# A change to a kernel

A Trainium2 kernel in raw Bass. Each change is traced through the code before it is run; then its result is given, and at the end why.

## The inputs

From the reference program:

~~~python
D_MODEL = 1024
BATCH = 1
SEQ = 1024
DEPTH = 1
DEC_BATCH = 8
DEC_SEQ = 4
PAST_LEN = 4096
PAGE_SIZE = 128
POOL_WINDOWS = (2, 4, 8, 16)
N_POOL_GROUPS = len(POOL_WINDOWS)
POOL_WIDTH = D_MODEL // 2
POOL_GROUP = POOL_WIDTH // N_POOL_GROUPS
POOL_HIST = max(POOL_WINDOWS) - 1
ATTN_GROUPS = ((128, 1), (512, 4), (2048, 16))
N_ATTN_GROUPS = len(ATTN_GROUPS)
HEAD_DIM = 64
HEADS_PER_GROUP = D_MODEL // 256
GROUP_WIDTH = HEADS_PER_GROUP * HEAD_DIM
ROPE_THETA = 10000.0
QB = 128
D_FF = 11 * D_MODEL // 4
CONV_W = 3
RMS_EPS = 1e-6
GATE_OFF = POOL_WIDTH + 3 * N_ATTN_GROUPS * GROUP_WIDTH
IN_WIDTH = GATE_OFF + 2 * D_MODEL
kernel_name = 'hybrid_pool_dilated_attn_convffn_step'
_drawn_inputs = setup_inputs
def setup_inputs(seed: int = 0) -> dict:
    key = jax.random.key(seed)
    ks = iter(jax.random.split(key, 32))
    def nrm(shape, scale):
        return scale * jax.random.normal(next(ks), shape, jnp.float32)
    wb = [min(w, PAST_LEN) for w, _ in ATTN_GROUPS]
    kvs = (DEPTH, DEC_BATCH)
    hd = (HEADS_PER_GROUP, HEAD_DIM)
    return {
        'x_prompt': nrm((BATCH, SEQ, D_MODEL), 1.0),
        'x_sample': nrm((DEC_BATCH, DEC_SEQ, D_MODEL), 1.0),
        'state_pool': nrm((DEPTH, DEC_BATCH, POOL_HIST, POOL_WIDTH), 1.0),
        'cache_k_w128': nrm(kvs + (wb[0],) + hd, 1.0),
        'cache_v_w128': nrm(kvs + (wb[0],) + hd, 1.0),
        'cache_k_w512': nrm(kvs + (wb[1],) + hd, 1.0),
        'cache_v_w512': nrm(kvs + (wb[1],) + hd, 1.0),
        'cache_k_w2048': nrm(kvs + (wb[2],) + hd, 1.0),
        'cache_v_w2048': nrm(kvs + (wb[2],) + hd, 1.0),
        'state_ffn_conv': nrm((DEPTH, DEC_BATCH, CONV_W - 1, 2 * D_FF), 1.0),
        'norm_mix_pre': 1.0 + nrm((DEPTH, D_MODEL), 0.05),
        'norm_mix_post': 1.0 + nrm((DEPTH, D_MODEL), 0.05),
        'norm_ffn_pre': 1.0 + nrm((DEPTH, D_MODEL), 0.05),
        'norm_ffn_post': 1.0 + nrm((DEPTH, D_MODEL), 0.05),
        'w_in': nrm((DEPTH, D_MODEL, IN_WIDTH), D_MODEL ** -0.5),
        'b_gate': nrm((DEPTH, 2 * D_MODEL), 0.1),
        'pool_w': nrm((DEPTH, N_POOL_GROUPS, POOL_GROUP, POOL_GROUP), POOL_GROUP ** -0.5),
        'pool_scale': 1.0 + nrm((DEPTH, POOL_WIDTH), 0.1),
        'w_branch_pool': nrm((DEPTH, POOL_WIDTH, D_MODEL), POOL_WIDTH ** -0.5),
        'w_branch_attn': nrm((DEPTH, GROUP_WIDTH, D_MODEL), GROUP_WIDTH ** -0.5),
        'w_out': nrm((DEPTH, D_MODEL, D_MODEL), D_MODEL ** -0.5),
        'ffn_w_up': nrm((DEPTH, D_MODEL, 2 * D_FF), D_MODEL ** -0.5),
        'ffn_conv_w': nrm((DEPTH, CONV_W, 2 * D_FF), CONV_W ** -0.5),
        'ffn_conv_b': nrm((DEPTH, 2 * D_FF), 0.02),
        'ffn_w_down': nrm((DEPTH, D_FF, D_MODEL), D_FF ** -0.5),
    }
def setup_inputs(seed=0):
    import zlib
    import numpy as np
    out = dict(_drawn_inputs(seed))
    spreads = {}
    factors = {'ffn_conv_b': 3.542}
    for name, (base, spread) in spreads.items():
        noise = np.random.default_rng([zlib.crc32(name.encode()), seed]).standard_normal(out[name].shape)
        drawn = base * np.exp(spread * noise) if base else spread * noise
        out[name] = __import__('jax').numpy.asarray(drawn.astype(out[name].dtype))
    for name, factor in factors.items():
        out[name] = (out[name] * factor).astype(out[name].dtype)
    return out
~~~

## The kernel

This version passes the check below. Parts that the changes do not touch are left out, as marked.

~~~python
from contextlib import ExitStack
import numpy as np
import concourse.bass as bass
from concourse import mybir
F32 = mybir.dt.float32
F32R = mybir.dt.float32r
ALU = mybir.AluOpType
ACT = mybir.ActivationFunctionType
AX_X = mybir.AxisListType.X
P = 128
D = 1024
KC = D // P
TP = 1024
NB, NT = 8, 4
TS = NB * NT
T = TP + TS
PAST = 4096
NH, DH = 4, 64
GW = NH * DH
WINDOWS = ((128, 1), (512, 4), (2048, 16))
NG = len(WINDOWS)
QKV = 3 * GW
POOLS = (2, 4, 8, 16)
PW = 512
HIST = 15
GATE = PW + NG * QKV
# ... lines 27 to 30 left out
NTILE = 9
LAST = T - P
OWN = P - TS
NBLK = 3
BW = T // NBLK
HALF, BH, HK = T // 2, T // 4, KC // 2
ORDER = (0, 4, 1, 5, 2, 6, 3, 7, 8)
# ... lines 38 to 41 left out
NU = 8
STRIDE = (1, 4, 8)
def first_token(g, u):
    return (u * P, TP // 2 * (u % 2) + u // 2, u)[g]
def has_prev(g, u):
    return (u > 0, u % 2 == 1, False)[g]
def constants():
    inv = (np.float32(10000.0) ** (-np.arange(0, DH, 2, dtype=np.float32) / np.float32(DH))).astype(np.float32)
    pos = np.concatenate([np.arange(TP), np.tile(PAST + np.arange(NT), NB)]).astype(np.float32)
    ang = (pos[:, None] * inv[None, :]).astype(np.float32)
# ... lines 52 to 58 stand in the diff
    mask[:, 0] = np.where(k >= q, 0, MASKED)
    mask[:, 1] = np.where(k <= q, 0, MASKED)
    mask[:, 2] = np.where((k <= q) & (k % 2 == q % 2), 0, MASKED)
    t = (np.arange(P) // NH % NT)[:, None]
    smask = np.zeros((P, P + NT), np.float32)
    smask[:, :P] = np.where(k >= t, 0, MASKED)
    smask[:, P:] = np.where(np.arange(NT)[None, :] <= t, 0, MASKED)
    cnt = np.ones((P, 4, 16), np.float32)
    for g, w in enumerate(POOLS):
        cnt[:, g] = w / np.minimum(np.arange(16) + 1, w)
    return {"c_ident": np.eye(P, dtype=np.float32), "c_rope": rope, "c_mask": mask, "c_smask": smask, "c_count": cnt}
def build(nc, io):
    ctx = ExitStack()
    with ctx:
# ... lines 73 to 75 left out
        def at(offset):
            place = [base + offset]
            def sb(name, shape, dt=F32):
                t = nc.alloc_sbuf_tensor_at(name, shape, dt, offset=place[0])
                place[0] += -(-4 * int(np.prod(shape[1:])) // 64) * 64
                assert place[0] <= nc.sbuf_usable_end, name
                return t
            sb.end = lambda: place[0] - base
            return sb
        sb = at(0)
# ... lines 86 to 98 left out
        PNAT = sb.end()
        pnat = sb("pnat", [HIST + TS, PW])
        sat = sb("sat", [TS, GW])
        SAT_END = sb.end()
# ... lines 103 to 114 left out
        hT_hi = sb("hT_hi", [P, KC, T], F32R)
        hT_lo = sb("hT_lo", [P, KC, T], F32R)
        V = sb.end()
        sb = at(TW)
        wv_hi = sb("wv_hi", [P, KC, GW], F32R)
        wv_lo = sb("wv_lo", [P, KC, GW], F32R)
        qw_stage = [sb(f"qw_stage{s}", [P, 2 * GW]) for s in range(4)]
        assert sb.end() <= HT
        sb = at(V)
        xnat = sb("xnat", [P, NTILE, D])
        X_END = sb.end()
        sb = at(V)
        wqk_hi = sb("wqk_hi", [P, KC, 2 * GW], F32R)
        wqk_lo = sb("wqk_lo", [P, KC, 2 * GW], F32R)
        W_END = sb.end()
        rt1 = sb("rt1", [P, 2 * GW])
        rt2 = sb("rt2", [P, 2 * GW])
        assert sb.end() <= X_END
        sb = at(X_END)
        zr = [sb(f"zr{s}", [P, 2 * GW]) for s in range(3)]
# ... lines 135 to 137 left out
        rope = sb("rope", [P, NG * NU + 1, 96])
        vsm = sb("vsm", [P, GW])
        QKV_END = sb.end()
        sb = at(W_END)
# ... lines 142 to 147 left out
        sb = at(Y)
# ... lines 149 to 151 left out
        merged = sb("merged", [P, KC, T])
        SPT = sb.end()
        sPT = sb("sPT", [P, NG, P])
        SPT_END = sb.end()
# ... lines 156 to 161 stand in the diff
        assert sb.end() <= SAT_END and sb_.end() <= SPT_END
        sb = at(Z)
        vr = [sb(f"vr{s}", [P, GW]) for s in range(10)]
        QKT = sb.end()
# ... lines 166 to 173 left out
        sb = at(PM)
# ... lines 175 to 177 left out
        sb = at(Z)
# ... lines 179 to 181 left out
        sb = at(Y)
# ... lines 183 to 188 left out
        sb = at(V)
# ... lines 190 to 201 left out
        sb = at(V)
# ... lines 203 to 213 left out
        sb = at(V)
# ... lines 215 to 220 left out
        sb = at(HT)
# ... lines 222 to 227 left out
        row = at(PNAT)("row", [P, D])
        sb = at(Z + 4 * KC * T)
# ... lines 230 to 236 left out
        sb = at(HT)
# ... lines 238 to 261 left out
        sb = at(XB + 3 * 4 * D)
# ... lines 263 to 266 left out
        sb = at(Z + 4 * KC * T)
# ... lines 268 to 272 left out
        for i, sb in ((2, at(Y)), (3, at(Z))):
# ... lines 274 to 280 left out
        sb, sb_ = at(Y + 4 * HK * T), at(Z + 4 * HK * T)
# ... lines 282 to 286 left out
        NWD, LATE = 4, 2
        DOWN = [(G, f) for G in range(3) for f in range(FC)]
        PS = ctx.enter_context(nc.psum_tensor("PS", [P, 8, 512], F32))
        zs = nc.dram_tensor("zs", (NG, TS, QKV), F32, kind="Internal").ap()
        zv = nc.dram_tensor("zv", (NG - 1, TP, GW), F32, kind="Internal").ap()
        os_ = nc.dram_tensor("os", (NG, TP, OW), F32, kind="Internal").ap()
        ats = nc.dram_tensor("ats", (TS * NH, DH), F32, kind="Internal").ap()
# ... lines 294 to 307 left out
        def rows_of(dram, g, u):
            if g == 0:
                return dram[u * P:u * P + P, :]
            if g == 1:
# ... lines 312 to 319 stand in the diff
            return x[:, k, t0:t0 + step * (P - 1) + 1:step]
        def stored(g, u):
            return u == NU - 1 if g == 0 else g == 2 or u % 2 == 1
        def keep_rows(dram, g, u):
# ... lines 324 to 335 left out
        def tile_of(n):
            return (TP, TS) if n == 8 else (n * P, P)
        def need(engine, s, count):
            if count > 0:
                engine.wait_ge(s, count)
# ... lines 341 to 354 left out
        ht_hi = [sem(f"ht_hi{n}") for n in range(2)]
        ht_done = [sem(f"ht_done{n}") for n in range(2)]
# ... lines 357 to 360 left out
        v_done = sem("v_done")
        v_ready = sem("v_ready")
        rope_part = sem("rope_part")
        rope_done = sem("rope_done")
# ... lines 365 to 368 left out
        zsm_out = sem("zsm_out")
# ... lines 370 to 418 left out
        s_step = sem("s_step")
# ... lines 420 to 459 left out
        w_sum, w_hi, w_lo, p_done, u_out, c_out = a_max, a_qkT, a_negm, a_turned, a_exp, a_out
# ... lines 461 to 470 left out
        def _(sp):
# ... lines 472 to 483 left out
            def load_qw(g, part, k):
                q, width = g * 16 + 8 * part + k, (GW, 2 * GW)[part]
                c0 = PW + g * QKV + (2 * GW, 0)[part]
# ... lines 487 to 570 left out
            sp.wait_ge(rope_done, NG * NTILE)
# ... lines 572 to 596 left out
            def load_ga(i):
                for a in range(2):
                    c0 = GATE + D + (2 * i + a) * P
# ... lines 600 to 626 left out
            def load_up(f):
                sp.wait_ge(w_lo, f * 7 + (U0 - 5))
# ... lines 629 to 633 left out
                sp.wait_ge(w_lo, f * 7 + (U0 - 2))
# ... lines 635 to 641 left out
            for i, n in enumerate(ORDER):
                t0, rows = tile_of(n)
                sp.wait_ge(o_x2, i + 1 + 2)
                sp.dma_start(x2s[t0:t0 + rows, :], xb[i % 4][0:rows, :]).then_inc(x2_out, 16)
# ... lines 646 to 663 left out
            def load_down(q):
                G, f = DOWN[q]
                slot, c0 = q % NWD, 3 * P * G
# ... lines 667 to 672 left out
                sp.dma_start(as_stage[slot][:, 0:wide], acts[f * P:f * P + P, c0:c0 + wide]).then_inc(wd_in[slot], 16)
            sp.wait_ge(w_lo, 7 * FC - 5 + U0)
# ... lines 675 to 678 left out
            sp.wait_ge(w_lo, 7 * FC - 2 + U0)
# ... lines 680 to 689 left out
            for q in range(NWD, len(DOWN)):
                load_down(q)
                if q == 8:
# ... lines 693 to 697 left out
                    sp.dma_start(xnat[0:TS, 8, :], x2s[TP:T, :]).then_inc(x_in[2], 16)
# ... lines 699 to 714 left out
        def _(pool):
            pool.memset(eps[:, :], EPS).then_inc(pool_set, 1)
            pool.wait_ge(gain_in, 16)
            for dst, src in ((mask[:, :], io["c_mask"].rearrange("p b k -> p (b k)")), (smask[:, :], io["c_smask"]), (count[:, :, :], io["c_count"]),
                             (par_a[0:16, :], io["b_gate"][0].rearrange("(j p) -> j p", p=P)),
                             (par_a[16:20, :], io["pool_scale"][0].rearrange("(j p) -> j p", p=P)),
                             (par_a[20:20 + 2 * FC, :], io["ffn_conv_b"][0].rearrange("(j p) -> j p", p=P)),
                             (par_a[20 + 2 * FC:NPAR_A, :], io["ffn_conv_w"][0, 2].rearrange("(j p) -> j p", p=P)),
                             (par_b[:, :], io["ffn_conv_w"][0, 0:2].rearrange("a (j p) -> (a j) p", p=P))):
                pool.dma_start(dst, src).then_inc(const_in, 16)
# ... lines 725 to 731 stand in the diff
                    pool.dma_start(zv[g - 1, u * P:u * P + P, :], vnat[u % 4][:, :]).then_inc(vn_out[u % 4], 16)
                    if g == 2 or u >= 4:
                        r0 = u * P if g == 2 else (u - 4) * P
                        pool.dma_start(outs["v", g, "p"][0, r0:r0 + P, :], vnat[u % 4][:, :]).then_inc(vn_out[u % 4], 16)
# ... lines 736 to 742 stand in the diff
                n = g * NU + u
                pool.wait_ge(a_out, n + 1)
                pool.dma_start(rows_of(os_[g], g, u), ost[n % 4][:, :]).then_inc(ost_out[n % 4], 16)
            def sample_product(g, b):
                n = g * NB + b
                pool.wait_ge(sk_in[n % 2], 32 * (n // 2 + 1))
                k = kt[n % 2][:, 0:1, :].to_broadcast([P, NT, GW]) if g == 0 else kt[n % 2][:, :, :]
                pool.tensor_tensor(qb[n % 2][:, :, :], k, qb[n % 2][:, :, :], ALU.mult).then_inc(s_prod, 1)
# ... lines 751 to 769 left out
            pool.wait_ge(zsm_out, 32 * NG)
# ... lines 771 to 781 left out
            for i, n in enumerate(ORDER):
# ... lines 783 to 788 left out
                pool.tensor_tensor(t_sum[4][:, :, a:b], h1[:, HK:KC, a:b], t_sum[2][:, :, a:b], ALU.subtract).then_inc(t_sums, 1)
            for x, (n, b) in enumerate(((4, 0), (4, 1), (1, 0), (1, 1))):
                pool.wait_ge(t_hi_done, U0 + 5 + x)
                pool.tensor_tensor(t_lo[n][:, :, b * BH:(b + 1) * BH], t_sum[n][:, :, b * BH:(b + 1) * BH],
                                   t_hi[n][:, :, b * BH:(b + 1) * BH].bitcast(F32), ALU.subtract).then_inc(t_sums, 1)
            pool.wait_ge(o_mm, 9 + 2)
            pool.memset(chist[:, :, :], 0.0).then_inc(pool_set, 1)
            def sums(f):
                x11, x12, x21, x22 = (tw_stage[a][:, h * HK:(h + 1) * HK, :] for a in range(2) for h in range(2))
                pool.wait_ge(w_lo, f * 7 + (U0 - 1))
                pool.wait_ge(wq_in[1][0], f * 16 + (WQ0[1] + 16))
                pool.wait_ge(wq_in[1][1], f * 16 + (WQ0[1] + 16))
                pool.tensor_tensor(ws_sum[0][:, :, :], x21, x22, ALU.add).then_inc(w_sum, 1)
                pool.wait_ge(wq_in[0][0], f * 16 + (WQ0[0] + 16))
                pool.wait_ge(w_sum, f * 4 + (U0 + 1))
                pool.tensor_tensor(ws_sum[1][:, :, :], ws_sum[0][:, :, :], x11, ALU.subtract).then_inc(w_sum, 1)
                pool.tensor_tensor(ws_sum[2][:, :, :], x11, x21, ALU.subtract).then_inc(w_sum, 1)
                pool.wait_ge(w_lo, f * 7 + U0)
                pool.wait_ge(wq_in[0][1], f * 16 + (WQ0[0] + 16))
                pool.wait_ge(w_sum, f * 4 + (U0 + 2))
                pool.tensor_tensor(ws_sum[3][:, :, :], x12, ws_sum[1][:, :, :], ALU.subtract).then_inc(w_sum, 1)
# ... lines 810 to 828 left out
        def _(pe):
# ... lines 830 to 835 left out
            def turn_tile(u, tiles, n, s, bank):
                pe.wait_ge(hn_ready[u], n + 1)
                pe.wait_ge(ht_done[u], n + 1)
                for c in range(KC):
# ... lines 840 to 845 stand in the diff
                    pe.wait_ge(v_ready, g * NTILE + n - 1)
                else:
                    need(pe, rope_done, g * NTILE - 1 + n)
                if g == 0:
                    pe.wait_ge(ht_done[0], n + 1 + 2)
# ... lines 851 to 856 stand in the diff
                last.then_inc(v_done, 1)
            def qk_slot(g, j):
                bank = (j + 1) % 2
                if j >= 2:
                    pe.wait_ge(rope_done, g * NTILE + j - 1)
                else:
                    pe.wait_ge(v_ready, g * NTILE + 8 + j)
# ... lines 864 to 871 stand in the diff
                n = g * NU + u
                pe.wait_ge(rope_done, g * NTILE + u + 2)
                need(pe, a_qkT, n)
                bank = 6 if g == 2 else 2
                if (g, u) == (2, 0):
                    pe.wait_ge(a_pT_hi, 2 * NU)
                for c in range(4):
                    last = pe.transpose(PS[:, bank, c * P:(c + 1) * P], zr[(u + 1) % 3][:, c * P:(c + 1) * P], ident[:, :])
# ... lines 880 to 882 left out
            def score_unit(g, u):
                n = g * NU + u
                pe.wait_ge(a_qkT, n + 1)
                need(pe, a_max, n)
# ... lines 887 to 949 left out
            def channels(pair, s, kc, x_hi, x_lo, free, copied, between=None, first=None):
                bank = 3 * s if first is None else first
# ... lines 952 to 961 left out
            def map_pooled(m):
                bank = (3, 0, 3, 3)[m]
# ... lines 964 to 973 left out
            pe.wait_ge(rope_done, NG * NTILE)
# ... lines 975 to 1068 left out
            def out_tile(i):
                t0, rows = tile_of(ORDER[i])
# ... lines 1071 to 1085 left out
            def turn_out(i):
                rows, bank = tile_of(ORDER[i])[1], 6 if i == 8 else 4 + 2 * (i % 2)
                pe.wait_ge(hn_ready[1], i + 1)
                pe.wait_ge(ht_done[1], i + 2 if i == 8 else i + 1)
# ... lines 1090 to 1109 left out
            def product(n, q, slot, bank, blocks=(0, 1)):
                hi, lo = RIGHT[n]
                pe.wait_ge(w_lo, q + (U0 + 1))
# ... lines 1113 to 1156 left out
            pe.wait_ge(ht_done[1], 7 + 2)
# ... lines 1158 to 1163 left out
            for G in range(3):
                tiles = [(3 * G + x, (3 * G + x) % 4, x * P) for x in range(3)]
                def part(f, n, pair, t0):
                    slot, rows = (G * FC + f) % NWD, tile_of(n)[1]
                    if n == 8:
                        passes = ((2 * TS, wd_hi), (TS, wd_lo))
# ... lines 1170 to 1193 left out
                for x, (n, pair, t0) in enumerate(late):
                    for f in range(FC - LATE, FC):
                        pe.wait_ge(wd_lo_done, G * FC + f + 1)
                        mm = part(f, n, pair, t0)
# ... lines 1198 to 1202 left out
        def _(act):
# ... lines 1204 to 1207 left out
            def split_turned(u, n):
                t0, c0 = (TP, OWN) if n == 8 else (n * P, 0)
                bank = 2 + 2 * u + 2 * (n % 2)
                act.wait_ge(ht_turned[u], n + 1 + 2)
# ... lines 1212 to 1217 stand in the diff
            act.activation(rms[:, 0, 0:1], eps[:, 0:1], ACT.Sqrt)
            def square(n):
                act.wait_ge(xr_in[n % 4], 16 * (n // 4 + 1 + (n == 8)))
                act.wait_ge(ss_done, n + 1)
# ... lines 1222 to 1225 left out
            def split_qw(g, part, k):
                width, dst = ((GW, wv_hi), (2 * GW, wqk_hi))[part]
                act.wait_ge(qw_in[k % 4], g * 64 + 16 * (2 * part + k // 4 + 1))
                if k == 0:
# ... lines 1230 to 1240 stand in the diff
            def copy_turned(g, u):
                act.wait_ge(a_turned, g * NU + u + 1)
                act.activation(qkT[u % 3][:, :, :].rearrange("p c t -> p (c t)"), PS[:, 6 if g == 2 else 2, :],
                               ACT.Copy).then_inc(a_qkT, 1)
# ... lines 1245 to 1253 left out
            def probs_out(g, u):
# ... lines 1255 to 1257 left out
                need(act, a_pv, n)
                if g == 2:
                    act.activation(PTm[:, :, P:2 * P], PS[:, 5, :].rearrange("p (h k) -> p h k", h=NH), ACT.Copy).then_inc(a_pT_lo, 1)
                else:
                    act.activation(PTm[:, 0:2, b0 * P:2 * P], PS[:, 5, :].rearrange("p (h k) -> p h k", h=2)[:, :, b0 * P:2 * P],
                                   ACT.Copy).then_inc(a_pT_lo, 1)
# ... lines 1264 to 1288 left out
            act.activation(cols[:, :], PS[:, 6, 0:NPAR_A + NPAR_B], ACT.Copy).then_inc(par_done, 1)
            def split_tw(pair, s, kc):
                act.wait_ge(tw_in[s], pair * 16 + 16)
                act.wait_ge(tp_done[s], pair)
                act.activation(tw_hi[s][:, 0:kc, :], tw_stage[s][:, 0:kc, :], ACT.Copy).then_inc(tw_hi_done, 1)
            def pool_ext(m):
# ... lines 1295 to 1305 left out
                act.activation(ptail[:, m, :], PS[:, 3 * s + 2, BW - TS - HIST:BW], ACT.Copy).then_inc(p_ext, 1)
            def pool_hi(m):
# ... lines 1308 to 1310 left out
                act.activation(zp_hi[:, :], zp[:, :], ACT.Copy).then_inc(p_hi, 1)
            def pool_scaled(m):
                act.wait_ge(p_mm, m + 1)
                if m == 0:
                    act.wait_ge(s_sum, NG * NB)
                    act.wait_ge(zsm_out, 32 * NG)
                    for s in range(3):
                        act.wait_ge(zr_out[s], zr_stored(2 * NTILE + 6 + s))
                bank = (3, 0, 3, 3)[m]
# ... lines 1320 to 1341 left out
            act.activation(pw_hi[:, :, :], pw_stage[:, :, :], ACT.Copy).then_inc(pw_split, 1)
            act.wait_ge(s_negm, 1)
            act.activation(P_[:, :], S_[:, :], ACT.Exp, bias=snm[:, 0:1], scale=SCALE, accum_out=sden[:, 0:1]).then_inc(s_exp, 1)
            for m in range(4):
# ... lines 1346 to 1350 left out
                if m == 0:
                    act.wait_ge(s_turned, 2)
                    act.activation(sPT[:, :, :].rearrange("p g k -> p (g k)"), PS[:, 7, 0:NG * P], ACT.Copy).then_inc(s_pT_out, 1)
            pool_scaled(3)
            act.wait_ge(pool_hist_t, 2)
            act.activation(pnat[:, :], PS[0:HIST + TS, 7, :], ACT.Copy).then_inc(p_nat, 1)
# ... lines 1357 to 1368 left out
            def gate_attn(j):
# ... lines 1370 to 1372 left out
                bank = 3 if j else 0
                act.activation(sga[j % 2][:, :].rearrange("p (b t) -> p b t", b=NBLK), PS[:, bank:bank + 3, 0:BW], ACT.Sigmoid,
                               bias=bgate[:, j + KC:j + KC + 1]).then_inc(sga_done, 1)
            def attn_turned(i):
                act.wait_ge(c_turned, i + 1)
                act.activation(attnT_hi[:, :, 2 * i * P:2 * (i + 1) * P].rearrange("p c (x t) -> p c x t", x=2),
                               PS[:, 7, :].rearrange("p (x c t) -> p c x t", x=2, c=2), ACT.Copy).then_inc(c_hi, 1)
            def split_wo(k):
# ... lines 1381 to 1384 left out
                act.activation(wo_hi[:, k, :], wo_stage[k][:, :], ACT.Copy).then_inc(wo_hi_done, 1)
# ... lines 1386 to 1394 left out
            act.activation(ba_hi[:, :, :], ba_stage[:, :, :], ACT.Copy).then_inc(ba_split, 1)
            attn_turned(3)
            act.wait_ge(c_turned, 4 + 1)
            act.activation(attnT_hi[:, :, TP:T], PS[:, 7, 0:2 * TS].rearrange("p (c t) -> p c t", c=2), ACT.Copy).then_inc(c_hi, 1)
# ... lines 1399 to 1408 left out
            def split_merged(i):
                t0, rows = tile_of(ORDER[i])
# ... lines 1411 to 1425 left out
            def pre_norm(i):
# ... lines 1427 to 1429 left out
                act.activation(row[0:rows, :], xb[i % 4][0:rows, :], ACT.Square, accum_out=ss[0:rows, 1, n:n + 1]).then_inc(ss_done, 1)
# ... lines 1431 to 1433 left out
            def out_turned(i):
                t0, rows = tile_of(ORDER[i])
                bank = 6 if i == 8 else 4 + 2 * (i % 2)
# ... lines 1437 to 1442 left out
                act.activation(h2_hi[:, HK:KC, t0:t0 + rows], both[:, HK:KC, 0:rows], ACT.Copy).then_inc(ht_hi[1], 1)
            def split_weights(q, slot, src):
                if not isinstance(q, int) or q >= 4:
                    act.wait_ge(p_done, q + (U0 - 3))
                act.activation(wr_hi[slot][:, :, :], src, ACT.Copy).then_inc(w_hi, 1)
# ... lines 1448 to 1453 left out
            def split_t(n, b):
                act.activation(t_hi[n][:, :, b * BH:(b + 1) * BH], t_sum[n][:, :, b * BH:(b + 1) * BH], ACT.Copy).then_inc(t_hi_done, 1)
            act.wait_ge(sum_done, KC)
            act.activation(mg_first[:, KC - 2:KC, :], merged[:, KC - 2:KC, 0:P], ACT.Copy).then_inc(mg_hi_done, 1)
            split_merged(1)
            for i in range(NTILE):
# ... lines 1460 to 1464 left out
                if i == 8:
                    act.wait_ge(o_mm, 9 + 2)
                    summed(0, 0, 2, 2)
                    act.wait_ge(ht_done[1], 6 + 2)
# ... lines 1469 to 1477 left out
            act.activation(p1[:, :, :], PS[:, 2:4, 0:BH], ACT.Copy).then_inc(u_out, 1)
            out_turned(8)
            act.wait_ge(ht_done[1], 9 + 2)
# ... lines 1481 to 1483 left out
            def split_down(q):
# ... lines 1485 to 1490 left out
                act.activation(as_hi[slot][:, 0:wide], as_stage[slot][:, 0:wide], ACT.Copy).then_inc(wd_hi_done, 1)
# ... lines 1492 to 1498 left out
            def tails(f):
                act.wait_ge(ctail_t, f)
                for a in range(2):
                    act.activation(ctail[a][:, 0:2], cext[a][:, TP:TP + 2], ACT.Copy)
                    act.activation(ctail[a][:, 2:2 + 2 * NB].rearrange("p (b t) -> p b t", t=2),
                                   cext[a][:, 2 + TP:CW_].rearrange("p (b t) -> p b t", t=6)[:, :, 4:6], ACT.Copy).then_inc(ctail_done, 1)
# ... lines 1505 to 1508 left out
            def tails_out(f):
                act.wait_ge(ctail_t, f + 1)
                act.wait_ge(cnat_out, f * 32)
                act.activation(cnat[:, :, :].rearrange("p a c -> p (a c)"), PS[0:2 + 2 * NB, 7, 0:2 * P], ACT.Copy).then_inc(cnat_done, 1)
            def up(f, r, first=False, last=False):
                if not first:
# ... lines 1515 to 1518 left out
                    act.activation(p1[:, :, :], PS[:, 2:4, 0:BH], ACT.Copy).then_inc(u_out, 1)
# ... lines 1520 to 1570 left out
        def _(dve):
            def credit(s, n):
                dve.nop().then_inc(s, n)
            credit(ht_done[0], 2)
            credit(ht_done[1], 2)
# ... lines 1576 to 1582 left out
                dve.reciprocal(rstd[:, u, lo:hi], rms[:, u, lo:hi]).then_inc(rstd_done[u], 1)
                dve.wait_ge(rstd_done[u], part)
            def scale(u, n, tiles, gain):
                dve.wait_ge(ht_turned[u], n + 1)
                dve.scalar_tensor_tensor(tiles[n % 2][:, :], xr[n % 4][:, :] if u == 0 else xnat[:, n, :], rstd[:, u, n:n + 1], gain[:, :],
                                         ALU.mult, ALU.mult).then_inc(hn_ready[u], 1)
            def low(u, n):
# ... lines 1590 to 1598 stand in the diff
            def low_qw(g, part, k):
                width, hi, lo = ((GW, wv_hi, wv_lo), (2 * GW, wqk_hi, wqk_lo))[part]
                dve.wait_ge(qw_hi, g * 16 + 8 * part + k + 1)
                dve.tensor_tensor(lo[:, k, :], qw_stage[k % 4][:, 0:width], hi[:, k, :].bitcast(F32),
                                  ALU.subtract).then_inc(qw_lo, 1)
            def rotate(g, j):
                slot, bank, row = g * NTILE + j, (j + 1) % 2, g * NU + j - 1 if j else NG * NU
                z = PS[:, bank, :]
                dve.wait_ge(qk_done, slot + 1)
                if j >= 3:
                    need(dve, a_turned, g * NU + j - 3)
                elif g:
                    dve.wait_ge(a_turned, (g - 1) * NU + j + 6)
                if j == 3:
# ... lines 1613 to 1628 stand in the diff
                dve.wait_ge(a_scored, n + 1)
                need(dve, ost_out[n % 4], 16 * (n // 4))
                need(dve, a_pT, n)
                if n == 0:
                    dve.wait_ge(const_in, 16 * 8)
                add = mask[:, 2 * P:3 * P] if g == 2 else mask[:, lo:2 * P]
                for h in range(NH):
                    c, hh = divmod(h, 2)
                    last = dve.tensor_tensor_reduce(Pm[:, h, lo:2 * P], PS[:, 3 + hh, 2 * c * P + lo:2 * (c + 1) * P], add,
                                                    1.0, -3.0e38, ALU.add, ALU.max, ost[n % 4][:, GW + h:GW + h + 1])
                last.then_inc(a_max, 1)
                dve.wait_ge(a_max, n + 1)
                need(dve, a_exp, n)
                dve.tensor_scalar(negm[:, :], ost[n % 4][:, GW:GW + NH], -SCALE, None, ALU.mult).then_inc(a_negm, 1)
            def probs_out(g, u):
# ... lines 1644 to 1646 left out
                need(dve, a_pv, n)
# ... lines 1648 to 1688 left out
            def low_tw(pair, s, kc):
                dve.wait_ge(tw_hi_done, pair * 2 + (s + 1))
                dve.tensor_tensor(tw_lo[s][:, 0:kc, :], tw_stage[s][:, 0:kc, :], tw_hi[s][:, 0:kc, :].bitcast(F32),
                                  ALU.subtract).then_inc(tw_lo_done, 1)
            for g in range(NG):
                if g:
                    for n in range(NTILE):
                        if n < KC:
# ... lines 1697 to 1702 stand in the diff
                    beat(g, j)
                    if (g, j) != (2, 8):
                        rotate(g, j)
                    if g + 1 < NG and j < KC:
# ... lines 1707 to 1712 left out
            dve.tensor_tensor(pw_lo[:, :, :], pw_stage[:, :, :], pw_hi[:, :, :].bitcast(F32), ALU.subtract).then_inc(pw_split, 1)
            dve.memset(pext[:, 0:16], 0.0).then_inc(p_step, 1)
            dve.memset(pext[:, 16 + TP:EW].rearrange("p (b t) -> p b t", t=20)[:, :, 0:1], 0.0).then_inc(p_step, 1)
# ... lines 1716 to 1720 left out
            def pool_tile(m):
# ... lines 1722 to 1724 left out
                while w < POOLS[m]:
                    dst = bufs[0]
                    step(dve.tensor_tensor(dst[:, 2 * w - 1:EW], src[:, 2 * w - 1:EW], src[:, w - 1:EW - w], ALU.add))
                    src, bufs, w = dst, bufs[::-1], 2 * w
                step(dve.tensor_tensor(src[:, 16:32], src[:, 16:32], count[:, m, :], ALU.mult))
                low_tw(*((1, 0, KC), (1, 1, KC), (PAIR_GP, 0, KC), (PAIR_GP, 1, 4))[m])
                step(dve.scalar_tensor_tensor(zp[:, 0:TP], src[:, 16:16 + TP], 1.0 / w, pext[:, 16:16 + TP],
                                              ALU.mult, ALU.subtract))
                tail = [x[:, 16 + TP:EW].rearrange("p (b t) -> p b t", t=20)[:, :, 16:20] for x in (src, pext)]
                dve.scalar_tensor_tensor(zp[:, TP:T].rearrange("p (b t) -> p b t", t=NT), tail[0], 1.0 / w, tail[1],
                                         ALU.mult, ALU.subtract).then_inc(p_zp, 1)
            def pool_low(m):
                dve.wait_ge(p_hi, m + 1)
                dve.tensor_tensor(zp_lo[:, :], zp[:, :], zp_hi[:, :].bitcast(F32), ALU.subtract).then_inc(p_lo, 1)
            def pool_scaled(m):
                bank = (3, 0, 3, 3)[m]
                dve.wait_ge(p_out_hi, m + 1)
                dve.scalar_tensor_tensor(poolT_lo[:, m, :].rearrange("p (b t) -> p b t", b=NBLK),
# ... lines 1743 to 1749 stand in the diff
                dve.wait_ge(s_step, done[0])
            dve.wait_ge(s_rows_in, 16 * (NG * NH + 2 * NT * NH))
            sstep(dve.tensor_tensor(sq[:, 0:NT, :], snew[:, :, 0, :], srow[:, 0, 0:1, :].to_broadcast([P, NT, DH]), ALU.mult))
            sstep(dve.tensor_tensor(sq[:, NT:NT + 2, :], srow[:, 1:3, 1, :], srow[:, 1:3, 0, :], ALU.mult))
            sstep(dve.tensor_reduce(S_[:, NG * P:NK], sq[:, :, :], AX_X, ALU.add))
            sstep(dve.tensor_tensor(S_[:, NG * P:NG * P + NT], S_[:, NG * P:NG * P + NT], smask[:, P:P + NT], ALU.add))
            dve.wait_ge(s_turned, 1)
            sstep(dve.tensor_tensor(S_[:, 0:P], PS[:, 7, 0:P], smask[:, 0:P], ALU.add))
            sstep(dve.tensor_copy(S_[:, P:NG * P], PS[:, 7, P:NG * P]))
            sstep(dve.tensor_reduce(smx[:, :], S_[:, :], AX_X, ALU.max))
            dve.tensor_scalar(snm[:, :], smx[:, :], -SCALE, None, ALU.mult).then_inc(s_negm, 1)
            dve.wait_ge(s_exp, 1)
            sstep(dve.reciprocal(srd[:, :], sden[:, :]))
            sstep(dve.tensor_scalar(oacc[:, :], snew[:, 0, 1, :], P_[:, NG * P:NG * P + 1], None, ALU.mult))
            for n in range(1, NT + 2):
                v = snew[:, n, 1, :] if n < NT else srow[:, n - NT + 1, 2, :]
                sstep(dve.scalar_tensor_tensor(oacc[:, :], v, P_[:, NG * P + n:NG * P + n + 1], oacc[:, :], ALU.mult, ALU.add))
# ... lines 1767 to 1772 left out
            def gated(j, last):
# ... lines 1774 to 1778 left out
                dve.tensor_tensor(merged[:, bass.ds(j, 1), :].rearrange("p a (b t) -> p (a b) t", b=NBLK), PS[:, 3:6, 0:BW],
                                  sg[:, :].rearrange("p (b t) -> p b t", b=NBLK), ALU.mult).then_inc(merge_done, 1)
            NSTEP = 10
            def combine(n):
                done = [0]
                def step(ins):
                    ins.then_inc(c_step, 1)
                    done[0] += 1
                    dve.wait_ge(c_step, n * NSTEP + done[0])
# ... lines 1788 to 1799 left out
                for g in range(NG):
                    part = dve.tensor_tensor(cnum[:, g, :].rearrange("p (h d) -> p h d", d=DH),
# ... lines 1802 to 1818 left out
            dve.tensor_tensor(oT[:, :], PS[0:DH, 6, 2 * P:3 * P], oT[:, :], ALU.add).then_inc(s_oT, 1)
            def low_attn(i):
                dve.wait_ge(c_hi, i + 1)
                lo, hi = (x[:, :, 2 * i * P:2 * (i + 1) * P].rearrange("p c (x t) -> p c x t", x=2) for x in (attnT_lo, attnT_hi))
                dve.tensor_tensor(lo, PS[:, 7, :].rearrange("p (x c t) -> p c x t", x=2, c=2), hi.bitcast(F32),
                                  ALU.subtract).then_inc(c_lo, 1)
            def gated_attn(j):
                bank, g = 3 if j == KC - 1 else 0, sga[j % 2]
                dve.wait_ge(ba_done, j + 1)
                dve.wait_ge(sga_done, j + 1)
                dve.tensor_tensor(g[:, :].rearrange("p (b t) -> p b t", b=NBLK), PS[:, bank:bank + 3, 0:BW],
                                  g[:, :].rearrange("p (b t) -> p b t", b=NBLK), ALU.mult).then_inc(ba_used, 1)
                dve.wait_ge(ba_used, j + 1)
                dve.tensor_tensor(merged[:, j, :], merged[:, j, :], g[:, :], ALU.add).then_inc(sum_done, 1)
# ... lines 1833 to 1838 left out
            dve.tensor_scalar(oacc[:, :], oacc[:, :], srd[:, 0:1], None, ALU.mult).then_inc(s_oT, 1)
# ... lines 1840 to 1844 left out
            dve.tensor_tensor(ba_lo[:, :, :], ba_stage[:, :, :], ba_hi[:, :, :].bitcast(F32), ALU.subtract).then_inc(ba_split, 1)
            low_attn(3)
            dve.wait_ge(c_hi, 4 + 1)
            dve.tensor_tensor(attnT_lo[:, :, TP:T], PS[:, 7, 0:2 * TS].rearrange("p (c t) -> p c t", c=2),
                              attnT_hi[:, :, TP:T].bitcast(F32), ALU.subtract).then_inc(c_lo, 1)
# ... lines 1850 to 1855 left out
            def low_first(lo, hi, part):
                dve.wait_ge(mg_hi_done, part)
                dve.tensor_tensor(mg_lo[:, lo:hi, 0:P], merged[:, lo:hi, 0:P], mg_first[:, lo:hi, :].bitcast(F32),
                                  ALU.subtract).then_inc(mg_done, 1)
# ... lines 1860 to 1871 left out
            def low_merged(i):
                t0, rows = tile_of(ORDER[i])
                dve.wait_ge(mg_hi_done, i + 2)
                dve.tensor_tensor(mg_lo[:, :, t0:t0 + rows], merged[:, :, t0:t0 + rows], mg_hi[i % 2][:, :, 0:rows].bitcast(F32),
                                  ALU.subtract).then_inc(mg_done, 1)
            def residual(i):
# ... lines 1878 to 1882 left out
                dve.scalar_tensor_tensor(row[0:rows, :], PS[0:rows, 2 * (i % 2):2 * (i % 2) + 2, :].rearrange("p b n -> p (b n)"),
                                         prstd[0:rows, 0, n:n + 1], gpost[0:rows, :], ALU.mult, ALU.mult).then_inc(o_step, 1)
                dve.wait_ge(o_step, i * 2 + 2)
                dve.wait_ge(x_in[i % 4], 16 * (i // 4 + 1))
                dve.tensor_tensor(xb[i % 4][0:rows, :], xb[i % 4][0:rows, :], row[0:rows, :], ALU.add).then_inc(o_x2, 1)
            def renorm(i):
# ... lines 1889 to 1893 left out
                dve.scalar_tensor_tensor(row[0:rows, :], xb[i % 4][0:rows, :], rstd[0:rows, 1, n:n + 1], gb2[0:rows, :],
                                         ALU.mult, ALU.mult).then_inc(hn_ready[1], 1)
            steps = [0]
            def out_turned(i):
                t0, rows = tile_of(ORDER[i])
                bank = 6 if i == 8 else 4 + 2 * (i % 2)
                front = min(max(HALF - t0, 0), rows)
                dve.wait_ge(ht_hi[1], i + 1)
# ... lines 1902 to 2028 left out
            def gated_up(i, x):
# ... lines 2030 to 2032 left out
                need = i * 16
# ... lines 2034 to 2127 left out
~~~

## The check

Each version is built for the chip and then run in the instruction-level simulator with its race detector on. The run must end, and the outputs must be finite and agree with the reference within bounds. A version can fail by a data race, a semaphore race, a deadlock, NaN or inf, wrong values, a read of memory that it has not written, or a refusal by the build. The simulator fills memory that was never written with NaN and refuses most reads of bytes that still belong to an earlier tile.

## Change 1, to the kernel above

~~~diff
--- before.py
+++ after.py
@@ -52,7 +52,7 @@
     cos, sin = np.cos(ang).astype(np.float32), np.sin(ang).astype(np.float32)
     both = np.concatenate([cos, -sin, sin], axis=1)
     rows = np.stack([first_token(g, u) + STRIDE[g] * np.arange(P) for g in range(NG) for u in range(NU)]
-                    + [np.arange(LAST, T)])
+                    + [np.tile(np.arange(TP, T), P // TS)])
     rope = np.ascontiguousarray(both[rows].transpose(1, 0, 2))
     q, k = np.arange(P)[:, None], np.arange(P)[None, :]
     mask = np.zeros((P, 3, P), np.float32)
@@ -156,6 +156,7 @@
         sct = sb("sct", [P, NG, P])
         srow = sb("srow", [P, NG, 3, DH])
         snew = sb("snew", [P, NT, 2, DH])
+        smp = [at(SAT_END)("smp0", [P, HK, 2 * TS], F32R), sb("smp1", [P, HK, 2 * TS], F32R)]
         assert QKV_END <= Z
         sb, sb_ = at(PNAT), at(SPT)
         vnat = [sb(f"vnat{s}", [P, GW]) for s in range(3)] + [sb_("vnat3", [P, GW])]
@@ -312,8 +313,6 @@
                 return dram.rearrange("(n p r) c -> n r p c", p=P, r=4)[u % 2, u // 2]
             return dram.rearrange("(p r) c -> r p c", r=8)[u]
         def tokens(x, g, u, k):
-            if u == NU:
-                return x[:, k, LAST:T]
             t0, step = first_token(g, u), STRIDE[g]
             if step == 1:
                 return x[:, k, t0:t0 + P]
@@ -725,7 +724,7 @@
             def store_v(g, u):
                 pool.wait_ge(v_ready, g * NTILE + u + 1)
                 if u == NU:
-                    pool.dma_start(zs[g, :, 2 * GW:QKV], vsm[OWN:P, :]).then_inc(zsm_out, 16)
+                    pool.dma_start(zs[g, :, 2 * GW:QKV], vsm[0:TS, :]).then_inc(zsm_out, 16)
                 elif g == 0:
                     pool.dma_start(outs["v", 0, "p"][0], vr[u][:, :]).then_inc(v_out, 16)
                 else:
@@ -736,7 +735,7 @@
             def store_qk(g, j):
                 pool.wait_ge(rope_done, g * NTILE + j + 1)
                 if j == 0:
-                    pool.dma_start(zs[g, :, 0:2 * GW], zr[0][OWN:P, :]).then_inc(zsm_out, 16)
+                    pool.dma_start(zs[g, :, 0:2 * GW], zr[0][0:TS, :]).then_inc(zsm_out, 16)
                 else:
                     pool.dma_start(keep_rows(outs["k", g, "p"][0], g, j - 1), zr[j % 3][:, GW:2 * GW]).then_inc(zr_out[j % 3], 16)
             def store_attn(g, u):
@@ -840,6 +839,11 @@
                     last = pe.transpose(PS[:, bank + c // 4, (c % 4) * P:(c % 4 + 1) * P],
                                         tiles[s][:, c * P:(c + 1) * P], ident[:, :])
                 last.then_inc(ht_turned[u], 1)
+            def sample_rows(bank, w_hi, w_lo, width, k):
+                passes = (((2 * TS, smp[k // HK][:, k % HK, :], w_hi), (TS, smp[k // HK][:, k % HK, 0:TS], w_lo)))
+                for i, (rows, x, w) in enumerate(passes if k < KC - 1 else passes[::-1]):
+                    last = pe.matmul(PS[0:rows, bank, 0:width], x, w[:, k, :], start=(k == 0 and i == 0), stop=(k == KC - 1 and i == 1))
+                return last
             def v_slot(g, n):
                 bank = n % 2
                 if n >= 2:
@@ -851,6 +855,9 @@
                 for k in range(KC):
                     if n == 0:
                         pe.wait_ge(qw_lo, g * 16 + k + 1)
+                    if n == NU:
+                        last = sample_rows(bank, wv_hi, wv_lo, GW, k)
+                        continue
                     for i, (x, w) in enumerate(((hT_hi, wv_hi), (hT_hi, wv_lo), (hT_lo, wv_hi))):
                         last = pe.matmul(PS[:, bank, 0:GW], tokens(x, 0, n, k), w[:, k, :],
                                          start=(k == 0 and i == 0), stop=(k == KC - 1 and i == 2))
@@ -864,8 +871,10 @@
                 for k in range(KC):
                     if j == 0:
                         pe.wait_ge(qw_lo, g * 16 + 8 + k + 1)
+                        last = sample_rows(bank, wqk_hi, wqk_lo, 2 * GW, k)
+                        continue
                     for i, (x, w) in enumerate(((hT_hi, wqk_hi), (hT_hi, wqk_lo), (hT_lo, wqk_hi))):
-                        last = pe.matmul(PS[:, bank, :], tokens(x, g, j - 1 if j else NU, k), w[:, k, :],
+                        last = pe.matmul(PS[:, bank, :], tokens(x, g, j - 1, k), w[:, k, :],
                                          start=(k == 0 and i == 0), stop=(k == KC - 1 and i == 2))
                 last.then_inc(qk_done, 1)
             def turn_unit(g, u):
@@ -1212,6 +1221,10 @@
                 act.activation(hT_hi[:, :, t0:t0 + P - c0],
                                PS[:, bank:bank + 2, :].rearrange("p b (c t) -> p (b c) t", t=P)[:, :, c0:P],
                                ACT.Copy).then_inc(ht_hi[u], 1)
+                if n == 8:
+                    for h in range(2):
+                        act.activation(smp[h][:, :, 0:TS], PS[:, bank + h, :].rearrange("p (c t) -> p c t", t=P)[:, :, c0:P],
+                                       ACT.Copy).then_inc(ht_hi[u], 1)
             act.dma_start(ident[:, :], io["c_ident"]).then_inc(ident_in, 16)
             act.dma_start(gb[:, :], io["norm_mix_pre"][0].partition_broadcast(P)).then_inc(gain_in, 16)
             act.wait_ge(pool_set, 1)
@@ -1230,11 +1243,9 @@
                     need(act, (v_done, qk_done)[part], g * NTILE)
                 act.activation(dst[:, k, :], qw_stage[k % 4][:, 0:width], ACT.Copy).then_inc(qw_hi, 1)
             def copy_v(g, n):
+                if n == NU:
+                    return
                 act.wait_ge(v_done, g * NTILE + n + 1)
-                if n == NU:
-                    need(act, zsm_out, 32 * g)
-                    act.activation(vsm[:, :], PS[:, n % 2, 0:GW], ACT.Copy).then_inc(v_ready, 1)
-                    return
                 if g:
                     need(act, vn_out[n % 4], vn_stored(g, n))
                 act.activation((vnat[n % 4] if g else vr[n])[:, :], PS[:, n % 2, 0:GW], ACT.Copy).then_inc(v_ready, 1)
@@ -1590,9 +1601,15 @@
                 t0, c0 = (TP, OWN) if n == 8 else (n * P, 0)
                 dve.wait_ge(ht_hi[u], n + 1)
                 bank = 2 + 2 * u + 2 * (n % 2)
-                dve.tensor_tensor(hT_lo[:, :, t0:t0 + P - c0],
+                last = dve.tensor_tensor(hT_lo[:, :, t0:t0 + P - c0],
                                   PS[:, bank:bank + 2, :].rearrange("p b (c t) -> p (b c) t", t=P)[:, :, c0:P],
-                                  hT_hi[:, :, t0:t0 + P - c0].bitcast(F32), ALU.subtract).then_inc(ht_done[u], 1)
+                                  hT_hi[:, :, t0:t0 + P - c0].bitcast(F32), ALU.subtract)
+                if n == 8:
+                    dve.wait_ge(ht_hi[u], n + 3)
+                    for h in range(2):
+                        last = dve.tensor_tensor(smp[h][:, :, TS:2 * TS], PS[:, bank + h, :].rearrange("p (c t) -> p c t", t=P)[:, :, c0:P],
+                                                 smp[h][:, :, 0:TS].bitcast(F32), ALU.subtract)
+                last.then_inc(ht_done[u], 1)
             def norm(n):
                 reciprocals(0, n + 1, n, n + 1)
                 scale(0, n, hn, gb)
@@ -1613,16 +1630,32 @@
                     dve.wait_ge(zsm_out, 32 * (g + 1))
                 need(dve, zr_out[j % 3], zr_stored(slot - 3))
                 need(dve, rope_done, slot)
-                dve.tensor_tensor(rt1[:, :].rearrange("p (h c) -> p h c", c=32), z.rearrange("p (h c) -> p h c", c=32),
-                                  rope[:, row:row + 1, 0:32].to_broadcast([P, 16, 32]), ALU.mult).then_inc(rope_part, 1)
+                rows = P if j else 2 * TS
+                z, t1, t2 = z[0:rows], rt1[0:rows, :], rt2[0:rows, :]
+                dve.tensor_tensor(t1.rearrange("p (h c) -> p h c", c=32), z.rearrange("p (h c) -> p h c", c=32),
+                                  rope[0:rows, row:row + 1, 0:32].to_broadcast([rows, 16, 32]), ALU.mult).then_inc(rope_part, 1)
                 halves = z.rearrange("p (h a c) -> p h a c", a=2, c=32)
-                rot = rt2[:, :].rearrange("p (h a c) -> p h a c", a=2, c=32)
+                rot = t2.rearrange("p (h a c) -> p h a c", a=2, c=32)
                 for a in range(2):
                     dve.tensor_tensor(rot[:, :, a, :], halves[:, :, 1 - a, :],
-                                      rope[:, row:row + 1, 32 + 32 * a:64 + 32 * a].to_broadcast([P, 8, 32]),
+                                      rope[0:rows, row:row + 1, 32 + 32 * a:64 + 32 * a].to_broadcast([rows, 8, 32]),
                                       ALU.mult).then_inc(rope_part, 1)
-                dve.wait_ge(rope_part, 3 * (slot + 1))
-                dve.tensor_tensor(zr[j % 3][:, :], rt1[:, :], rt2[:, :], ALU.add).then_inc(rope_done, 1)
+                parts = 3 * (slot + 1) + 2 * (g + (j > 0))
+                dve.wait_ge(rope_part, parts)
+                if j:
+                    dve.tensor_tensor(zr[j % 3][:, :], t1, t2, ALU.add).then_inc(rope_done, 1)
+                    return
+                dve.tensor_tensor(zr[0][0:rows, :], t1, t2, ALU.add).then_inc(rope_part, 1)
+                dve.wait_ge(rope_part, parts + 1)
+                dve.tensor_copy(rt1[0:TS, :], zr[0][TS:rows, :]).then_inc(rope_part, 1)
+                dve.wait_ge(rope_part, parts + 2)
+                dve.tensor_tensor(zr[0][0:TS, :], zr[0][0:TS, :], rt1[0:TS, :], ALU.add).then_inc(rope_done, 1)
+            def sample_values(g):
+                dve.wait_ge(v_done, (g + 1) * NTILE)
+                need(dve, zsm_out, 32 * g)
+                dve.tensor_copy(vsm[0:TS, :], PS[TS:2 * TS, NU % 2, 0:GW]).then_inc(s_step, 1)
+                dve.wait_ge(s_step, g + 1)
+                dve.tensor_tensor(vsm[0:TS, :], PS[0:TS, NU % 2, 0:GW], vsm[0:TS, :], ALU.add).then_inc(v_ready, 1)
             def maxima(g, u):
                 n = g * NU + u
                 lo = 0 if has_prev(g, u) else P
@@ -1697,6 +1730,7 @@
                             low_qw(g, 1, n)
                         if n % 2 and n < NU:
                             beat(g - 1, 9 + n // 2)
+                sample_values(g)
                 for j in range(NTILE):
                     if (g, j) == (2, 8):
                         rotate(g, j)
@@ -1743,7 +1777,7 @@
                                          PS[:, bank:bank + 3, 0:BW], pscale[:, m:m + 1],
                                          poolT_hi[:, m, :].rearrange("p (b t) -> p b t", b=NBLK).bitcast(F32),
                                          ALU.mult, ALU.subtract).then_inc(p_out_lo, 1)
-            done = [0]
+            done = [NG]
             def sstep(ins):
                 ins.then_inc(s_step, 1)
                 done[0] += 1
~~~

### Trace

1. Hunks in order.
   - `constants`: the last rope row set becomes tokens TP..T tiled four times.
   - `smp`: two [P, 4, 64] F32R buffers, one at SAT_END and one behind `snew`.
   - `tokens`: the `u == NU` case goes.
   - `store_v`, `store_qk`: rows 0:32 of `vsm` and `zr[0]` are stored instead of OWN:P.
   - PE: `sample_rows` is used in `v_slot` n=8 (bank 0) and `qk_slot` j=0 (bank 1).
   - ACT `split_turned`: two extra copies at n=8 and two more `ht_hi` increments.
   - ACT `copy_v`: returns at n=8.
   - DVE `low`: fills the lo half of `smp`, and `ht_done` moves to the last instruction.
   - DVE `rotate`: 64 rows at j=0, with new `rope_part` counts.
   - DVE `sample_values`: new; reads bank 0, writes `vsm`, increments `s_step` and `v_ready`.
   - `done` starts at NG.

2. Rope rows: slot NG*NU = 24 holds tokens 1024..1055 four times. Partitions 0:32 (hi products) and 32:64 (lo products) carry the same 32 tokens, so both halves are rotated by the same angles. Rotation is linear, so adding the halves afterwards is right.

3. Space: each `smp` is 4*64*4 = 1024 bytes. `pnat` is 2048 bytes and `sat` 1024, so SAT_END = PNAT + 3072. `vnat0..2` fill exactly those 3072 bytes. `row`, 4096 bytes at PNAT, covers the `smp0` kilobyte; its printed uses are in the later out-projection phase. `smp1` follows `snew`. What else lies at either address is in left-out lines.

4. Are the `smp` shapes and indices right? For n=8, u=0 the bank is 2. `PS[:, 2+h, :]` viewed (c t) with t=128 is [P, 4, 128]; 96:128 gives [P, 4, 32], matching `smp[h][:, :, 0:32]`. Chunk k sits in half k//4 at k%4, as the PE reads it. Every byte of `smp` is written.

5. PE accumulation: at k=0 the 64-row hi-weight pass comes first with start, clearing bits on quadrants 0 and 1. The 32-row pass adds into rows 0:32. At k=7 the order is reversed, so the 64-row pass carries stop. Rows 0:32 get hi*w_hi + hi*w_lo; rows 32:64 get lo*w_hi. Their sum is the old three-product result. Widths 256 and 512 fit one bank.

6. `ht_hi[0]`: after tiles 0..7 it is 8, and tile 8 brings 9, 10, 11. DVE waits for 9, then `n + 3` = 11, before using `smp`. `ht_done[0]` comes from the last DVE instruction, and PE waits 8+1+2 = 11 in `v_slot(0, 8)` with the credit of 2. DVE is strict FIFO per the Trainium skill's PSUM page, so that increment covers the earlier writes. This count closes.

7. Does the same hunk share a PSUM bank? After `ht_hi` 9, DVE reads banks 2 and 3 for `hT_lo` while ACT issues the copies of bank 2 and then bank 3 into `smp`. Nothing orders these reads; only the later wait for 11 orders the second DVE group. The Trainium skill's PSUM page states that a ScalarE read and a VectorE read of one bank and quadrant collide. Whether the simulator reports read against read is not shown. This remains a possible fault.

8. `rotate` counts: g=0, j=0 gives parts = 3; the zr add makes 4 and the copy makes 5. At j=1, slot 1, three more make 8, and parts = 6+2 = 8. At g=2, j=0, slot 18, the earlier count is 54+4 = 58 and parts is 57+4 = 61. At g=2, j=8: 81+6 = 87. All agree. The copy from `zr[0]` partitions 32:64 to `rt1` 0:32 has one input, and both final adds have inputs starting at partition 0. `rt1` reuse is guarded by `need(dve, rope_done, slot)`. It closes.

9. `vsm`: `need(dve, zsm_out, 32 * g)` protects the previous stores. The adding instruction waits on `s_step` g+1, and PSUM plus SBUF inputs are legal. The later `sstep` counts start from 3, matching the three increments. Bank 0 is next written by `qk_slot(g, 1)`, which waits for `v_ready` g*9+9. The data path closes.

10. `v_ready` now has two incrementing engines. Do the values keep their meaning? Take g=0. ACT copies 0..7 supply eight increments, DVE `sample_values` the ninth. `v_slot(0, 8)` waits for `v_ready` n-1 = 7, so copies 0..6 only. Its `v_done` then reaches 9, and by `v_done` alone DVE may go on while ACT `copy_v(0, 7)` is still reading bank 1. If DVE increments first, `v_ready` reaches 8 without copy 7.

11. Who waits for 8? `qk_slot(0, 0)` waits `g * NTILE + 8 + j` = 8, then writes bank 1, which copy 7 reads. `store_v(0, 7)` also waits for 8, then stores `vr[7]`. Before the change all increments came from ACT in order, so 8 meant copy 7. For g=1 the values are 17 and 18, for g=2 26 and 27, with the same pattern.

12. Does another edge put copy 7 before the DVE increment? `sample_values` waits only for `v_done`, `zsm_out` and `s_step`. DVE has earlier waited for `qw_hi` through `low_qw(g, 1, 7)`, which orders copy 7 only if ACT issues `copy_v(g, 7)` before `split_qw(g, 1, 7)`. For g=0, `ht_hi` 11 would order it only if copy 7 precedes `split_turned(0, 8)`. The ACT loop with those calls is left out, so the edge is not shown.

13. Next-group increments cannot mix: `v_slot(g+1, 0)` waits for `rope_done` g*9+8, which needs `qk_slot` trips waiting for 9g+9. Only the 8/9 pair within a group is exposed.

14. Weighing: values, counts and shapes hold. Two ordering faults are possible, the unordered reads of banks 2 and 3, and the `v_ready` value of 9g+8 that either ACT or DVE can supply. The second removes a guarantee that two printed waits rely on, and only an edge in left-out lines could restore it. The forecast is a semaphore race on `v_ready`, with a pass nearly as likely and the bank conflict next.

Verdict before the run: it fails with a semaphore race (chance of passing: 45 in 100).

### Result

The version failed with a data race.

~~~text
PsumBankConflict: PSUM bank conflict (core 0): DVE READ(PS) and the earlier Activation READ(PS) both use PSUM bank 2, partitions 0-31, and nothing orders them: the earlier instruction is Activation instruction #51 and engine DVE is only synchronized with Activation instructions through #50.
Prior Instruction I-8806 : ACT Activation out=[dt.float32r@smp0_111_set:[[256, 128], [64, 4], [1, 32]]] in=[dt.float32@PS_set+1120:[[4096, 128], [128, 4], [1, 32]], 0, 1, 0] func=ActivationFunctionType.Copy  update:S[ht_hi0]++1
Current Instruction I-10422 : DVE TensorTensor wait:S[ht_hi0]>=9 out=[dt.float32r@hT_lo_75_set+1024:[[8448, 128], [1056, 8], [1, 32]]] in=[dt.float32@PS_set+1120:[[4096, 128], [128, 8], [1, 32]], dt.float32@hT_hi_74_set+1024:[[8448, 128], [1056, 8], [1, 32]]] op=AluOpType.subtract 
~~~

## Trying a fix

Step 7: I-10422 waits `ht_hi0` >= 9, covering Activation through #50, while #51 (I-8806) copies bank 2 into `smp0`; the wait needs count 11. Steps 10 to 12: `sample_values` can supply `v_ready` 9g+8 early, so it must wait for that count.

~~~diff
--- before.py
+++ after.py
@@ -1600,5 +1600,5 @@
             def low(u, n):
                 t0, c0 = (TP, OWN) if n == 8 else (n * P, 0)
-                dve.wait_ge(ht_hi[u], n + 1)
+                dve.wait_ge(ht_hi[u], n + 1 + 2 * (n == 8))
                 bank = 2 + 2 * u + 2 * (n % 2)
                 last = dve.tensor_tensor(hT_lo[:, :, t0:t0 + P - c0],
@@ -1606,5 +1606,4 @@
                                   hT_hi[:, :, t0:t0 + P - c0].bitcast(F32), ALU.subtract)
                 if n == 8:
-                    dve.wait_ge(ht_hi[u], n + 3)
                     for h in range(2):
                         last = dve.tensor_tensor(smp[h][:, :, TS:2 * TS], PS[:, bank + h, :].rearrange("p (c t) -> p c t", t=P)[:, :, c0:P],
@@ -1653,4 +1652,5 @@
             def sample_values(g):
                 dve.wait_ge(v_done, (g + 1) * NTILE)
+                dve.wait_ge(v_ready, g * NTILE + NU)
                 need(dve, zsm_out, 32 * g)
                 dve.tensor_copy(vsm[0:TS, :], PS[TS:2 * TS, NU % 2, 0:GW]).then_inc(s_step, 1)
~~~

At tile 8 all three ACT reads of banks 2 and 3 finish before the first DVE read; the ACT copies wait for nothing from `low`, so no cycle arises there. The `v_ready` wait puts copy 7 before the DVE increment, and count 9g+8 comes from ACT alone. A cycle through the left-out ACT loop is unlikely. The larger risk is an overlap of `smp0` or `smp1` with buffers in left-out lines, hidden so far. Chance of passing: 77 in 100.

The patched version passed the check.

The run confirms that the patched version passes, though it was not run on a chip. The `ht_hi` wait cures the conflict and gives up the overlap of `hT_lo` with the two `smp` copies. The `v_ready` wait was not tested alone. That `sample_values` "can supply `v_ready` 9g+8 early" depends on ACT's order in left-out lines, as does the forecast's "unlikely" cycle; neither is proven. The sentence that the ACT copies "wait for nothing from `low`" does not hold for `low` of tiles 0 to 6: they wait for `ht_turned[0]`, and `turn_tile` raises it for tile 8 only after `ht_done[0]` has reached 9, which takes the credit of 2 and `low` of tiles 0 to 6. No cycle follows from that.

## Why change 1 failed

The Trainium skill's PSUM page gives the rule: two engines in one bank and quadrant at once collide, reads against reads included, with `PSUM_COLLISION` and mostly wrong data. Before the change, one ACT copy read both banks at tile 8, so the wait for `n + 1` came after every ACT read of that tile. A chip would meet the collision whenever the two reads are in one bank and quadrant at the same time; this version was not run on one.

The trace in hindsight. Step 7 had the failing pair, but left it open: "Whether the simulator reports read against read is not shown." The check runs with a race detector on, and the skill page cited in that step counts ScalarE and VectorE reads as a collision. By the printed wait and the printed increments the order was missing, so "a possible fault" was too weak.

Step 14 then ranked `v_ready` above it, although step 12 admitted that ACT's issue order could order that pair. The trace named no such escape for the bank pair, and it comes earlier: `sample_values(0)` needs `v_done` 9, which needs the last `ht_done` increment of `low`. The `v_ready` race of steps 10 to 12 stays unconfirmed. The failing run did not report it, and the patched version added a wait against it together with the other mend, so its pass does not show whether that wait was needed.

Step 6 concerns an increment that PE waits for. Without a wait, a strict FIFO queue is only issue order, and the skill's VectorE page warns that DRAIN does not make same-engine read-after-write safe. With PE's wait, the last increment covers the earlier writes. The runs do not contradict the conclusion of step 6.

To carry over. When a change adds ACT reads of a PSUM bank after the instruction whose increment releases DVE, recount the value DVE waits for before its first access to that bank. A read by one engine beside a read by another still conflicts when both are in one bank and quadrant at once.
